# A change to a kernel

A Trainium2 kernel in Tile. Each change is traced through the code before it is run; then its result is given, and at the end why.

## The inputs

From the reference program:

~~~python
D_MODEL = 1024
BATCH = 1
SEQ = 512
DEPTH = 1
CTX_LEN = 256
GRID_W = 64
EPS = 1e-6
N_MOD = 9
D_FF = 2816
GLA_HEADS = 4
GLA_DK = D_MODEL // 8
GLA_DV = D_MODEL // 4
GLA_RANK = 16
GLA_TAU = 16.0
GLA_CHUNK = 64
DIFF_HEADS = 8
DIFF_DH = D_MODEL // 16
Q_BLOCK = 128
ROPE_BASE = 10000.0
GLA_QK = GLA_HEADS * GLA_DK
GLA_V = GLA_HEADS * GLA_DV
DIFF_QK = DIFF_HEADS * 2 * DIFF_DH
DIFF_V = DIFF_HEADS * 2 * DIFF_DH
IN_SPLITS = (GLA_QK, GLA_QK, GLA_V, GLA_V, 2 * GLA_RANK, DIFF_QK, DIFF_QK, DIFF_V, 2 * D_MODEL)
IN_COLS = 2 * GLA_QK + 2 * GLA_V + 2 * GLA_RANK + 2 * DIFF_QK + DIFF_V + 2 * D_MODEL
kernel_name = 'hybrid_gla_diffattn_macaron_dit'
_drawn_inputs = setup_inputs
def setup_inputs(seed: int = 0) -> dict:
    key = jax.random.key(seed)
    ks = jax.random.split(key, 30)
    f32 = jnp.float32
    def nrm(k, shape, scale):
        return jax.random.normal(k, shape, f32) * scale
    def gain(k, shape):
        return 1.0 + 0.02 * jax.random.normal(k, shape, f32)
    L = DEPTH
    return {
        'x': nrm(ks[0], (BATCH, SEQ, D_MODEL), 1.0),
        'c': nrm(ks[1], (BATCH, D_MODEL), 1.0),
        'ctx': nrm(ks[2], (BATCH, CTX_LEN, D_MODEL), 1.0),
        'c_ctx': nrm(ks[3], (D_MODEL,), 1.0),
        'w_ada': nrm(ks[4], (L, D_MODEL, N_MOD * D_MODEL), 0.5 * D_MODEL ** -0.5),
        'b_ada': nrm(ks[5], (L, N_MOD * D_MODEL), 0.02),
        'ffn1_norm': gain(ks[6], (L, D_MODEL)),
        'ffn1_w1': nrm(ks[7], (L, D_MODEL, D_FF), D_MODEL ** -0.5),
        'ffn1_w3': nrm(ks[8], (L, D_MODEL, D_FF), D_MODEL ** -0.5),
        'ffn1_w2': nrm(ks[9], (L, D_FF, D_MODEL), D_FF ** -0.5),
        'mix_norm': gain(ks[10], (L, D_MODEL)),
        'w_in': nrm(ks[11], (L, D_MODEL, IN_COLS), D_MODEL ** -0.5),
        'gla_gate_w2': nrm(ks[12], (L, 2, GLA_RANK, GLA_QK), GLA_RANK ** -0.5),
        'gla_gate_b': nrm(ks[13], (L, 2, GLA_QK), 0.1),
        'gla_out_norm': gain(ks[14], (L, GLA_V)),
        'diff_lambda': nrm(ks[15], (L, 4, DIFF_DH), 0.1),
        'diff_out_norm': gain(ks[16], (L, DIFF_V)),
        'w_branch_gla': nrm(ks[17], (L, GLA_V, D_MODEL), GLA_V ** -0.5),
        'w_branch_diff': nrm(ks[18], (L, DIFF_V, D_MODEL), DIFF_V ** -0.5),
        'w_out': nrm(ks[19], (L, D_MODEL, D_MODEL), D_MODEL ** -0.5),
        'ffn2_norm': gain(ks[20], (L, D_MODEL)),
        'ffn2_w1': nrm(ks[21], (L, D_MODEL, D_FF), D_MODEL ** -0.5),
        'ffn2_w3': nrm(ks[22], (L, D_MODEL, D_FF), D_MODEL ** -0.5),
        'ffn2_w2': nrm(ks[23], (L, D_FF, D_MODEL), D_FF ** -0.5),
        'final_norm': gain(ks[24], (D_MODEL,)),
    }
def setup_inputs(seed=0):
    import zlib
    import numpy as np
    out = dict(_drawn_inputs(seed))
    spreads = {}
    factors = {'ffn1_norm': 8.0,
     'mix_norm': 8.0,
     'gla_gate_w2': 2.75,
     'gla_gate_b': 8.0,
     'gla_out_norm': 25.507,
     'diff_lambda': 4.778,
     'diff_out_norm': 64.0,
     'ffn2_norm': 33.562,
     'final_norm': 8.032}
    for name, (base, spread) in spreads.items():
        noise = np.random.default_rng([zlib.crc32(name.encode()), seed]).standard_normal(out[name].shape)
        drawn = base * np.exp(spread * noise) if base else spread * noise
        out[name] = jnp.asarray(drawn.astype(out[name].dtype))
    for name, factor in factors.items():
        out[name] = (out[name] * factor).astype(out[name].dtype)
    return out
~~~

## The kernel

This version passes the check below. Parts that the changes do not touch are left out, as marked.

~~~python
import math
from contextlib import ExitStack
import numpy as np
import concourse.bass as bass
import concourse.tile as tile
from concourse import mybir
from concourse.masks import make_identity
F32 = mybir.dt.float32
F32R = mybir.dt.float32r
I32 = mybir.dt.int32
U8 = mybir.dt.uint8
AF = mybir.ActivationFunctionType
ALU = mybir.AluOpType
AX = mybir.AxisListType
PSUM = bass.MemoryType.PSUM
DRAM = bass.MemoryType.DRAM
P = 128
D = 1024
KT = D // P
TL = 512
TC = 256
T = TL + TC
# ... lines 23 to 29 stand in the diff
DH = 8
NL = 7
CK = 128
NCK = TL // CK
CW = CK + 1
PW = NCK * CW + TC + 1
C0 = NCK * CW
WPRI = 30
RB, WB = 2, 3
NH = 5
HN = TL // 2
HF = [(0, HN), (HN, HN)]
LAM_INIT = 0.8 - 0.6 * math.exp(-0.3 * 0)
V_BADA = 0
V_FFN1 = 72
V_MIX = 80
V_FFN2 = 88
# ... lines 47 to 50 left out
VW = 128
def layer(tc, a, out, dump=None, stop=None):
    nc = tc.nc
    V, S, G, PE, SY = nc.vector, nc.scalar, nc.gpsimd, nc.tensor, nc.sync
    es = ExitStack()
    def pool(name, bufs=1, **kw):
        return es.enter_context(tc.tile_pool(name=name, bufs=bufs, **kw))
# ... lines 58 to 69 left out
    def u(s):
        uid[0] += 1
        return f"{s}{uid[0]}"
# ... lines 73 to 78 left out
    V.memset(ones, 1.0)
    vec = cst.tile([P, VW], F32, name="vec")
    SY.dma_start(vec, a["vecs"])
    mods = cst.tile([P, 72, 2], F32, name="mods")
    modA = cst.tile([P, 5, KT], F32, name="modA")
    loaded = [None]
    def wload(src, w=1024, eng=None, hold=None):
        pl, n, wt = (*hold, w) if hold else (wp, WB, 1024)
        raw = wp.tile([P, 1024], F32, tag="raw", name=u("raw"), bufs=RB)
        hi = pl.tile([P, wt], F32R, tag="whi", name=u("whi"), bufs=n)
        lo = pl.tile([P, wt], F32R, tag="wlo", name=u("wlo"), bufs=n)
        with tc.high_priority(offset=WPRI):
            SY.dma_start(raw[:, :w], src)
            S.activation(hi[:, :w], raw[:, :w], AF.Copy)
            ld = (eng or V).tensor_tensor(lo[:, :w], raw[:, :w], hi[:, :w].bitcast(F32), op=ALU.subtract)
        loaded[0] = ld.ins
        return hi, lo
# ... lines 96 to 104 stand in the diff
            V.scalar_tensor_tensor(jk, w, 1.0, sc[:, i, :], op0=ALU.mult, op1=ALU.mult,
                                   accum_out=mods[:, j, i:i + 1])
    def ada_bias(m0, m1, which):
        for i in which:
            V.tensor_tensor(mods[:, m0 * 8:m1 * 8, i], mods[:, m0 * 8:m1 * 8, i],
                            vec[:, V_BADA + m0 * 8:V_BADA + m1 * 8], op=ALU.add)
    def mod_scale(dst, gv, m, i):
        V.scalar_tensor_tensor(modA[:, dst, :], mods[:, m * 8:m * 8 + 8, i], 1.0,
                               vec[:, gv:gv + KT], op0=ALU.add, op1=ALU.mult)
    def halves(ap):
        return ap.rearrange("p (t n) -> p t n", t=2)
    def newton(pool_, y, v, shp, tag):
        t = pool_.tile(shp, F32, tag=tag + "t", name=u("nt"))
        V.tensor_scalar(y.bitcast(I32), v.bitcast(I32), 1, None, op0=ALU.logical_shift_right)
        V.tensor_scalar(y.bitcast(I32), y.bitcast(I32), -1, 0x5F3759DF, op0=ALU.mult, op1=ALU.add)
        for _ in range(3):
            V.scalar_tensor_tensor(t, y, -0.5, y, op0=ALU.mult, op1=ALU.mult)
            V.tensor_tensor(t, t, v, op=ALU.mult)
            V.scalar_tensor_tensor(y, t, 1.5, y, op0=ALU.add, op1=ALU.mult)
    class Rms:
        def __init__(self, pool_, n):
            self.p, self.n, self.c = pool_, n, 0
            self.acc = pool_.tile([P, n], F32, tag="acc", name=u("acc"), bufs=2)
# ... lines 128 to 133 left out
        def add(self, ap, eng=V):
            sq = self.square()
            S.activation(sq, ap, AF.Square)
            if 1 < self.c < KT:
                eng.tensor_tensor(self.acc, self.acc, sq, op=ALU.add)
        def add2(self, ap, ap2):
# ... lines 140 to 142 left out
            G.tensor_tensor(halves(sq[:, n:]), ap2, ap2, op=ALU.mult)
# ... lines 144 to 146 left out
        def scale(self, start=None):
            nt = self.n // P
            pv = sm(u("pv"))
            with tc.issue_after(start) if start else ExitStack():
                for t in range(nt):
                    for i, q in enumerate((self.acc, self.sq)):
                        PE.matmul(pv[:, t:t + 1], q[:, t * P:(t + 1) * P], ones[:, 0:1], start=i == 0, stop=i == 1)
            v = self.p.tile([P, nt], F32, tag="rv", name=u("v"), bufs=2)
            y = self.p.tile([P, nt], F32, tag="ry", name=u("y"), bufs=2)
            V.tensor_scalar(v, pv[:, :nt], 1.0 / D, EPS, op0=ALU.mult, op1=ALU.add)
            newton(self.p, y, v, [P, nt], "nw")
            return y
        def finish(self, R, start=None, after=None):
            if not callable(R):
                R = lambda t, R=R: R[:, t * P:(t + 1) * P]
            nt = self.n // P
            y = self.scale(start)
            with tc.issue_after(after()) if after else ExitStack():
                for t in range(nt):
                    dg = self.p.tile([P, P], F32, tag="dg", name=u("dg"), bufs=3)
                    V.tensor_scalar(dg, ident, y[:, t:t + 1], None, op0=ALU.mult)
                    mm = PE.matmul(R(t), ones, dg, start=True, stop=True)
            return mm.ins
    def mod_h(pool_, x_, R, k, m, i, ai, hh, hl):
        n = x_.shape[-1]
        h = pool_.tile([P, n], F32, tag="h", name=u("h"), bufs=2)
        sh = mods[:, m * 8 + k, i:i + 1]
        V.scalar_tensor_tensor(h, x_, modA[:, ai, k:k + 1], R, op0=ALU.mult, op1=ALU.mult)
        S.activation(hh, h, AF.Identity, bias=sh)
        V.scalar_tensor_tensor(hl, h, sh, hh.bitcast(F32), op0=ALU.add, op1=ALU.subtract)
# ... lines 177 to 187 left out
    def mm_k(dst, w, h, k, segs):
        wh, wl = w
        ks = slice(k * P, (k + 1) * P)
        for o0, n in segs:
            PE.matmul(dst(o0, n), wl[:, ks], h.at(0, k, o0, n), start=(k == 0), stop=False)
        for i in (1, 0):
            for o0, n in segs:
                mm = PE.matmul(dst(o0, n), wh[:, ks], h.at(i, k, o0, n), start=False,
                               stop=(k == KT - 1 and i == 0))
        return mm.ins
    class Ffn:
        def __init__(self, w13, w2, h, segs):
            self.w13, self.w2, self.h, self.segs = w13, w2, h, segs
            self.tot = sum(n for _, n in segs)
            self.ring = {}
        def psum(self):
# ... lines 204 to 206 left out
        def up(self, f):
            pts, ds = self.psum()
            for i in range(2):
                w = wload(self.w13[f, i])
# ... lines 211 to 213 left out
        def act(self, f, pts):
            fp, parts = self.fp, [(0, self.tot)] if f < NF - 1 else HF
            s, g = [fp.tile([P, self.tot], F32, tag=t, name=u(t), bufs=2) for t in ("s", "g")]
            gh, gl = [fp.tile([P, self.tot], F32R, tag=t, name=u(t), bufs=8) for t in ("gh", "gl")]
# ... lines 218 to 220 left out
            for o0, n in parts:
                sl = slice(o0, o0 + n)
                self.mark = V.tensor_tensor(g[:, sl], s[:, sl], pts[1][:, sl], op=ALU.mult).ins
                S.activation(gh[:, sl], g[:, sl], AF.Copy)
                V.tensor_tensor(gl[:, sl], g[:, sl], gh[:, sl].bitcast(F32), op=ALU.subtract)
            self.ring[f] = (gh, gl)
        def down_w(self, f0, nf, m, eng=None, hold=None):
            off = f0 * D + m * nf * P
            return wload(self.w2[:, off:off + nf * P], nf * P, eng, hold)
        def down(self, f0, nf, m, parts, w=None):
            wh, wl = w or self.down_w(f0, nf, m)
            for x_, o0, n, gt in parts:
                pt = gm(u("dn"))
                for j in range(nf):
                    ks = slice(j * P, (j + 1) * P)
                    gh, gl = self.ring[f0 + j]
                    mm3(pt[:, :n], wh[:, ks], wl[:, ks], gh[:, o0:o0 + n], gl[:, o0:o0 + n], j == 0, j == nf - 1)
                mm = V.scalar_tensor_tensor(x_, pt[:, :n], gt, x_, op0=ALU.mult, op1=ALU.add)
            return mm.ins
        def run(self, first, parts, extra=None):
            prev = None
            for f0, nf in CHUNKS:
                for j in range(nf):
                    if f0 + j >= first:
                        self.up(f0 + j)
                    mark = self.mark
                    if j == 0 and prev is not None:
                        for m in range(KT):
                            mark = self.down(*prev, m, parts(m))
                    if extra is not None:
                        with tc.issue_after(mark):
# ... lines 252 to 266 stand in the diff
    HT = [(0, TH), (TH, TH)]
    h1 = Parts(B)
    h1.at = lambda i, k, o0, n: B[k // 4 * 2 + o0 // TH][i][:, k % 4, :]
    def psum2():
        t = [big(u("h13")) for _ in range(2)]
        return t, [(lambda o0, n, q=q: q[:, o0 // TH * 512:o0 // TH * 512 + TH]) for q in t]
    with tc.tile_pool(name="st", bufs=1) as sp_:
        scT = sp_.tile([P, KT, 32], F32, name="scT")
        V.memset(scT, 0.0)
        SY.dma_start(scT[:, :, 0:2], a["cT"])
        for k in range(0, KT, 2):
            SY.dma_start(xT[:, k:k + 2], a["x"][:, k:k + 2])
        S.activation(scT[:, :, 0:2], scT[:, :, 0:2], AF.Silu)
        xlat, xctx = xT[:, :, :, :LH], xT[:, :, :, LH:]
        r1 = Rms(sp_, T)
        for k in range(KT):
            r1.add2(xlat[:, k], xctx[:, k])
        pts, ds = psum2()
        ws = []
        R = gm(u("R")), gm(u("R"))
        ars = {}
        def ada_sum(k):
            aw = sp_.tile([P, KT, 256], F32, tag="aw", name=u("aw"), bufs=5)
            SY.dma_start(aw, a["ada01"][k])
            if k == 0:
                ws.extend(wload(w13[0, i], eng=G) for i in range(2))
            pa = sm(u("pa"))
            for kk in range(KT):
                g = 32 * (kk % 4)
                mm = PE.matmul(pa[g:g + 32, :256], scT[:, kk, :], aw[:, kk, :], start=kk < 4, stop=kk >= 4,
                               tile_position=(0, g))
            ars[k] = sp_.tile([P, 256], F32, tag="ar", name=u("ar"), bufs=3)
            S.activation(ars[k], pa[:, :256], AF.Copy)
            return mm.ins
        def ada_mods(k):
            pm = sm(u("pm"))
            for q in range(2):
                PE.transpose(pm[:, q * P:(q + 1) * P], ars[k][:, q * P:(q + 1) * P], ident)
            mt = sp_.tile([P, 2, 2], F32, tag="mt", name=u("mt"), bufs=3)
            V.tensor_reduce(mt, pm[:, :256].rearrange("p (q g i) -> p q i g", q=2, g=4)[:, :, 0:2, :], axis=AX.X,
                            op=ALU.add)
            for q in range(2):
                G.tensor_scalar(mods[:, 8 * q + k, :], mt[:, q, :],
                                vec[:, V_BADA + 8 * q + k:V_BADA + 8 * q + k + 1], None, op0=ALU.add)
            G.tensor_scalar(modA[:, 0:2, k], mods[:, 8 + k, :], 1.0, vec[:, V_FFN1 + k:V_FFN1 + k + 1],
                            op0=ALU.add, op1=ALU.mult)
        def ahead():
            ada_sum(0)
            ada_mods(0)
            return ada_sum(1)
        def tok(k):
            for i, (x_, R_) in enumerate(((xlat[:, k], R[0]), (xctx[:, k], R[1][:, :TC]))):
                V.scalar_tensor_tensor(x_, x_, modA[:, i, k:k + 1], halves(R_), op0=ALU.mult, op1=ALU.mult)
                S.activation(x_, x_, AF.Identity, bias=mods[:, k, i:i + 1])
# ... lines 321 to 332 stand in the diff
            if k + 2 < KT:
                with tc.issue_after(mark):
# ... lines 335 to 341 stand in the diff
        gh, gl = ring[f]
        s, p1, p3 = sums()[:, :T].rearrange("p (t n) -> p t n", t=2), *[q.rearrange("p (t n) -> p t n", t=2)[:, :, :TH] for q in pts]
        S.activation(s, p1, AF.Silu)
        V.tensor_tensor(s, s, p3, op=ALU.mult)
        S.activation(gh, s, AF.Copy)
        V.tensor_tensor(gl, s, gh.bitcast(F32), op=ALU.subtract)
    def sums():
        return sf.tile([P, D], F32, tag="Y", name=u("Y"), bufs=1)
    ring = {}
    def new_g(f):
        ring[f] = tuple(rg.tile([P, 2, TH], F32R, tag=t, name=u(t), bufs=4) for t in ("gh", "gl"))
    new_g(0)
# ... lines 354 to 376 stand in the diff
    adp = ada_es.enter_context(tc.tile_pool(name="adp", bufs=1, side="right"))
    sr = ada_es.enter_context(tc.tile_pool(name="sr", bufs=1, side="right"))
    sc = adp.tile([P, 2, D], F32, name="sc")
    SY.dma_start(sc[:, 0, :], a["c"].to_broadcast([P, D]))
# ... lines 381 to 399 stand in the diff
        return hi, lo
    def ring_w(raw):
        return split_w(raw, *(wp.tile([P, 1024], F32R, tag=t, name=u(t), bufs=WB) for t in ("whi", "wlo")))
    def prep(p, i):
        X = wp.tile([P, 1024], F32, tag="raw", name=u("raw"), bufs=RB)
        L = sf.tile([P, 1024], F32, tag="L", name=u("L"), bufs=1)
        A = sf.tile([P, 512], F32, tag="A", name=u("A"), bufs=1)
        Y = sums()
        l, r = slice(0, 512), slice(512, 1024)
        with tc.high_priority(offset=WPRI):
            SY.dma_start(X[:, l], w13[2 * p, i][:, l])
            SY.dma_start(A, w13[2 * p + 1, i][:, l])
            SY.dma_start(L[:, r], w13[2 * p + 1, i][:, r])
            SY.dma_start(L[:, l], w13[2 * p, i][:, r])
            V.tensor_tensor(X[:, r], A, L[:, r], op=ALU.add)
            V.tensor_tensor(Y[:, l], X[:, l], X[:, r], op=ALU.add)
            V.tensor_tensor(Y[:, r], X[:, l], A, op=ALU.add)
            V.tensor_tensor(A, Y[:, l], L[:, l], op=ALU.add)
            return ring_w(X), ring_w(Y), L, A
    def late(w):
        with tc.high_priority(offset=WPRI):
            return split_w(w[2], spare[1], spare[2]), split_w(w[3], spare[0][:, :512], spare[0][:, 512:])
    def prod(dst, w, c0, op, first):
        for k in range(4):
            ks = slice(c0 + k * P, c0 + (k + 1) * P)
            hi, lo = w[0][:, ks], w[1][:, ks]
            bh, bl = op[0][:, k, :], op[1][:, k, :]
            PE.matmul(dst, lo, bh, start=first and k == 0, stop=False, skip_group_check=True)
            PE.matmul(dst, hi, bl, start=False, stop=False, skip_group_check=True)
            mm = PE.matmul(dst, hi, bh, start=False, stop=k == 3, skip_group_check=True)
        return mm.ins
# ... lines 431 to 437 stand in the diff
        def out(q, c, neg, add=None, psum=None):
            f, h = 2 * p + q // 2, q % 2
            sq = s[:, q, :]
            if i == 0:
                if psum is None:
                    V.tensor_tensor(sq, c, add, op=ALU.add)
                return S.activation(sq, sq if psum is None else psum, AF.Silu, scale=-1.0 if neg else 1.0)
            if psum is None:
                V.tensor_tensor(c, c, add, op=ALU.add)
            src = c if psum is None else psum
            if neg:
# ... lines 449 to 491 stand in the diff
        return wload(w2d[:, off:off + nf * P], nf * P, eng, hold)
    LAT, CTX = (slice(0, LH), TL), (slice(LH, TH), TC)
    def down(f0, nf, w, c0, seg):
        (sl, n), (wh, wl) = seg, w
        pt = gm(u("dn"))
        o_ = halves(pt[:, :n])
# ... lines 498 to 530 stand in the diff
    mod_scale(3, V_MIX, 4, 1)
    mod_scale(4, V_FFN2, 7, 0)
    if dump is not None and "mods" in dump:
        V.memset(mods[:, 40:, 1], 0.0)
    dbg("mods", mods)
    xp = xs1.enter_context(tc.tile_pool(name="xp", bufs=1, side="right"))
    xl = xp.tile([P, KT, TL], F32, name="xl")
    xc = xp.tile([P, KT, TC], F32, name="xc")
    n2_es = ExitStack()
    n2 = n2_es.enter_context(tc.tile_pool(name="n2", bufs=1, side="right"))
    rl, rc = Rms(n2, TL), Rms(n2, TC)
    dnw, held = ffn_es.enter_context(tc.tile_pool(name="dnw", bufs=1)), []
    with tc.high_priority(offset=WPRI):
        for m in range(KT):
            SY.dma_start(halves(xl[:, m, :]), xs[:, m, :, :LH])
# ... lines 546 to 552 stand in the diff
        down_last(w, LAT, xl[:, m, :], gate[:, 0, m:m + 1])
        held += [w] * (m < NH)
        rl.add(xl[:, m, :])
    R2 = big(u("R"))
    rl.finish(R2)
    hx = new_h()
    for m in range(KT):
        w = held[m] if m < NH else down_w(*CHUNKS1[-1], m, G)
        down_last(w, CTX, xc[:, m, :], gate[:, 1, m:m + 1])
        rc.add(xc[:, m, :], G)
        mod_h(n2, xl[:, m, :], R2[:, :TL], m, 3, 0, 2, *[hx.at(q, m, 0, TL) for q in range(2)])
    dbg("x1", xl)
    dbg("c1", xc)
    ffn_es.close()
    if stop == "ffn1":
        n2_es.close()
        xs1.close()
        es.close()
# ... lines 571 to 574 left out
    def gemm_lat(blks, eng=None):
        ws = [wload(a["win"][b], eng=eng) for b in blks]
        pts = [gm(u("pl")) for _ in blks]
# ... lines 578 to 581 left out
    def mgate(pool_, tag, j, eng=None):
        pt, = gemm_lat([49 + j], eng)
        t = pool_.tile([P, TL], F32, tag=tag, name=u("mg"), bufs=2)
        S.activation(t, pt, AF.Tanh, scale=0.5)
        SY.dma_start(mgd[j], t)
    yp_es = ExitStack()
    ydp = yp_es.enter_context(tc.tile_pool(name="ydp", bufs=1))
    yD = ydp.tile([P, DH, TL], F32, tag="y0", name="yD")
    def gemm_fm(blk):
        w = wload(a["win"][blk])
        pl = gm(u("pl"))
        pc = sm(u("pc"))
        for k in range(KT):
            mm_k(lambda o0, n: pl if o0 == 0 else pc[:, :n], w, hx, k, [(0, TL), (TL, TC)])
        return pl, pc
    def tm_items(blk, nt, consume):
        w = []
        def item(t2):
            if not w:
                w.extend(wload(a["win"][blk + i]) for i in range(2))
            pt = gm(u("ptm"))
            for t in (t2, t2 + 1):
                o_ = pt[:, (t - t2) * 256:(t - t2 + 1) * 256]
                for k in range(KT):
                    wh, wl = w[k // 4]
# ... lines 607 to 609 left out
                    PE.matmul(o_, tl, wh[:, cs], start=f, stop=False)
                    PE.matmul(o_, th, wl[:, cs], start=False, stop=False)
                    PE.matmul(o_, th, wh[:, cs], start=False, stop=l)
            consume(t2, pt)
        return [lambda t2=t2: item(t2) for t2 in range(0, nt, 2)]
    def weave(gen, items):
        items = list(items)
        for _ in gen:
            if items:
                items.pop(0)()
# ... lines 620 to 622 left out
    with tc.tile_pool(name="lmp", bufs=1) as lp:
# ... lines 624 to 631 left out
        V.scalar_tensor_tensor(nlam, lam2[:, 1:2], -LAM_INIT, lam2[:, 0:1], op0=ALU.add, op1=ALU.subtract)
    with tc.tile_pool(name="dqp", bufs=1) as dq:
# ... lines 634 to 636 left out
        def rope(src, dst, scale):
# ... lines 638 to 640 left out
            V.scalar_tensor_tensor(t1, src, scale, cs_t[:, 0, :], op0=ALU.mult, op1=ALU.mult)
            V.scalar_tensor_tensor(sw, sw, scale, cs_t[:, 1, :], op0=ALU.mult, op1=ALU.mult)
# ... lines 643 to 645 left out
        def diff_q(pl):
            qh = dq.tile([P, TL], F32R, tag="qh", name=u("qh"), bufs=1)
            QQ = dq.tile([P, 2, 2, TL], F32R, tag="QQ", name=u("QQ"), bufs=3)
            qr = rope(pl, None, 0.125)
            S.activation(qh, qr, AF.Copy)
            V.tensor_tensor(qr, qr, qh.bitcast(F32), op=ALU.subtract)
# ... lines 652 to 657 left out
        def diff_k(blk):
            pl, pc = gemm_fm(blk)
            kr = dp.tile([P, T], F32, tag="kr", name=u("kr"), bufs=1)
            kh = dp.tile([P, T], F32R, tag="kh", name=u("kh"), bufs=1)
            KK = dp.tile([P, 2, T], F32R, tag="KK", name=u("KK"), bufs=3)
            S.activation(kr[:, TL:], pc[:, :TC], AF.Copy)
            rope(pl, kr[:, :TL], 1.0)
            S.activation(kh, kr, AF.Copy)
            V.tensor_tensor(kr, kr, kh.bitcast(F32), op=ALU.subtract)
            for c in range(2):
                r, o_ = slice(c * 64, (c + 1) * 64), slice((1 - c) * 64, (2 - c) * 64)
                SY.dma_start(KK[r, c, :].bitcast(F32), kh[r, :].bitcast(F32))
                SY.dma_start(KK[o_, c, :].bitcast(F32), kr[r, :])
            return KK
        def diff_items(un, st):
            b0 = un * 6
            def fq(hh):
                st[f"q{hh}"] = diff_q(gemm_lat([b0 + hh])[0])
            def fk(hh):
                st[f"k{hh}"] = diff_k(b0 + 2 + hh)
            def fv0():
                st["v"] = tuple(dp.tile([P, 6, 256], F32R, tag=t, name=u(t), bufs=2) for t in ("vh", "vl"))
            def ev(t2, pt):
                vh, vl = st["v"]
                p2 = pt.rearrange("p (a b) -> p a b", a=2)
                S.activation(vh[:, t2:t2 + 2, :], p2, AF.Copy)
                V.tensor_tensor(vl[:, t2:t2 + 2, :], p2, vh[:, t2:t2 + 2, :].bitcast(F32), op=ALU.subtract)
# ... lines 685 to 688 left out
        def attend(un, st):
            vh, vl = st["v"]
            def score(i):
# ... lines 692 to 694 left out
                e = dp.tile([P, 2, T], F32, tag="e", name=u("e"), bufs=2)
                st4 = dp.tile([P, 6], F32, tag="st4", name=u("st4"), bufs=4)
                for c in range(2):
                    sp = big(u("S"))
                    for q in (1, 0):
                        for n0, n1 in ((0, TL), (TL, T)):
                            PE.matmul(sp[:, n0:n1], QQ[:, q, c, qs], KK[:, c, n0:n1], start=q == 1, stop=q == 0)
                    V.reduce_max(st4[:, c:c + 1], sp[:, :T], axis=AX.X, negate=True)
                    S.activation(e[:, c, :], sp[:, :T], AF.Exp, bias=st4[:, c:c + 1],
# ... lines 704 to 706 left out
                S.activation(e[:, 0, :], e[:, 0, :], AF.Copy, scale=st4[:, 4:5])
# ... lines 708 to 711 left out
            def flip(i, e):
# ... lines 713 to 716 left out
                for j in range(6):
                    PE.transpose(tp[:, j * P:(j + 1) * P], e[:, 0, j * P:(j + 1) * P], ident)
                tv = tp[:, :T].rearrange("p (a b) -> p a b", a=6)
                asl = slice((i % 2) * P, (i % 2 + 1) * P)
                S.activation(ah[:, :, asl], tv, AF.Copy)
                V.tensor_tensor(al[:, :, asl], tv, ah[:, :, asl].bitcast(F32), op=ALU.subtract)
            def value(i2):
                ah, al = aT[i2]
                hh, half = i2 // 2, i2 % 2
                op = sm(u("o"))
                es_ = slice(hh * P, (hh + 1) * P)
                for j in range(6):
                    mm3(op[:, :256], vh[:, j, es_], vl[:, j, es_], ah[:, j, :], al[:, j, :], j == 0, j == 5)
                S.activation(yD[:, un * 2 + hh, half * 256:(half + 1) * 256], op[:, :256], AF.Copy)
# ... lines 731 to 743 left out
        df_es = ExitStack()
        st = {}
        for hh, pl in enumerate(gemm_lat([0, 1], G)):
            st[f"q{hh}"] = diff_q(pl)
        mgate(dq, "t1", 0, G)
        mgate(dq, "t1", 1, G)
        Rc = R2[:, TL:T]
# ... lines 751 to 753 left out
        n2_es.close()
        xs1.close()
        dp = df_es.enter_context(tc.tile_pool(name="dfp", bufs=1))
# ... lines 757 to 759 left out
        for un in range(1, 4):
            nst = {}
            weave(attend(un - 1, st), diff_items(un, nst))
            st = nst
        vD = cst.tile([P, DH, 4], F32, name="vD")
        def head_sums(un):
            pv = sm(u("pvd"))
            for hd in (2 * un, 2 * un + 1):
                sq = dq.tile([P, TL], F32, tag="t1", name=u("sqd"), bufs=2)
                S.activation(sq, yD[:, hd, :], AF.Square)
                for t in range(4):
                    c = hd % 2 * 4 + t
                    PE.matmul(pv[:, c:c + 1], sq[:, t * P:(t + 1) * P], ones[:, 0:1], start=True, stop=True)
            V.tensor_scalar(vD[:, 2 * un:2 * un + 2, :], pv[:, :8].rearrange("p (h t) -> p h t", h=2), 1.0 / 128, EPS,
                            op0=ALU.mult, op1=ALU.add)
        its = [lambda j=j: mgate(dq, "t1", j) for j in range(2, 10)]
        for un in range(3):
            its.insert(2 + 2 * un, lambda un=un: (its_mg.pop(0)(), head_sums(un)))
        its_mg = [its.pop(k) for k in (7, 5, 3)]
        weave(attend(3, st), its)
        head_sums(3)
        df_es.close()
    dbg("oD", yD)
    ygp = yp_es.enter_context(tc.tile_pool(name="ygp", bufs=1))
    yG = ygp.tile([P, KT, TL], F32, tag="y1", name="yG")
    gc_es = ExitStack()
    gcp = gc_es.enter_context(tc.tile_pool(name="gcp", bufs=1))
    msk = gcp.tile([P, NL, P], U8, name="msk")
    gG = gcp.tile([P, KT], F32, name="gG")
    V.tensor_scalar(gG, vec[:, V_GLA:V_GLA + KT], 0.5, None, op0=ALU.mult)
# ... lines 790 to 792 left out
    gi = gc_es.enter_context(tc.tile_pool(name="gip", bufs=1))
    bs = {}
    def split(yhl, y):
        for k in range(KT):
            S.activation(yhl[0][:, k, :], y[:, k, :], AF.Copy)
            V.tensor_tensor(yhl[1][:, k, :], y[:, k, :], yhl[0][:, k, :].bitcast(F32), op=ALU.subtract)
    def branch(br, j, th, yhl):
        z = bs["z"][:, j, :]
        SY.dma_start(th, mgd[br * 8 + j])
        w = wload(a["wbr"][br * 8 + j])
# ... lines 803 to 807 left out
        else:
            V.scalar_tensor_tensor(th, th, 1.0, pt, op0=ALU.add, op1=ALU.mult)
            V.tensor_tensor(z, z, th, op=ALU.add)
            S.activation(zh[:, j, :], z, AF.Copy)
            V.tensor_tensor(zl[:, j, :], z, zh[:, j, :].bitcast(F32), op=ALU.subtract)
    lr_es = ExitStack()
    lp = lr_es.enter_context(tc.tile_pool(name="lrp", bufs=1, side="right"))
# ... lines 815 to 819 left out
    mskf, w2f, lrf = scr[:, :NL * P], scr[:, 1024:2048], scr[:, 2048:2048 + T]
    SY.dma_start(mskf, a["msk"].rearrange("p l t -> p (l t)"))
    SY.dma_start(w2f, a["gw2"])
    pl, pc = gemm_fm(48)
# ... lines 824 to 826 left out
    for t in range(4):
        PE.transpose(ry[0:8, t * P:(t + 1) * P], yr[:, :, t], ident)
    rh = gi.tile([P, TL], F32R, tag="y", name="ryh", bufs=1)[0:8, :]
    rl_ = gi.tile([P, T], F32R, tag="k", name="ryl", bufs=2)[0:8, :TL]
    S.activation(rh, ry[0:8, :], AF.Copy)
    V.tensor_tensor(rl_, ry[0:8, :], rh.bitcast(F32), op=ALU.subtract)
    gD = lp.tile([P, DH], F32, name="gD")
    V.tensor_scalar(gD, vec[:, V_DIFF:V_DIFF + DH], 1.0 - LAM_INIT, None, op0=ALU.mult)
    def head_norm(hd):
        R = sm(u("Rd"))
        PE.matmul(R, selb[:, hd, :], rl_, start=True, stop=False)
        PE.matmul(R, selb[:, hd, :], rh, start=False, stop=True)
        V.scalar_tensor_tensor(yD[:, hd, :], yD[:, hd, :], gD[:, hd:hd + 1], R, op0=ALU.mult, op1=ALU.mult)
    w2h = lp.tile([P, 1024], F32R, name="w2h")
    S.activation(w2h, w2f, AF.Copy)
    V.tensor_tensor(w2h[64:128, :], w2f[64:128, :], w2h[64:128, :].bitcast(F32), op=ALU.subtract)
    lrs = lp.tile([P, T], F32R, name="lrs")
    S.activation(lrf[:, :TL], pl, AF.Copy)
    S.activation(lrf[:, TL:], pc[:, :TC], AF.Copy)
    S.activation(lrs, lrf, AF.Copy)
    for q in (1, 3):
        r = slice(q * 32, q * 32 + 32)
        V.tensor_tensor(lrs[r, :], lrf[r, :], lrs[r, :].bitcast(F32), op=ALU.subtract)
    G.tensor_copy(msk, mskf.rearrange("p (l t) -> p l t", l=NL))
    abs_ = {}
    def gate_exp(hd):
        for d in range(2):
            z = big(u("z"))
            wsl = slice(d * 512 + hd * P, d * 512 + (hd + 1) * P)
            PE.matmul(z[:, :TL], w2h[:, wsl], lrs[:, :TL], start=True, stop=True)
            PE.matmul(z[:, TL:T], w2h[:, wsl], lrs[:, TL:], start=True, stop=True)
            gb = vec[:, V_GB + d * 4 + hd:V_GB + d * 4 + hd + 1]
            ab = abs_[hd, d] = lp.tile([P, T], F32, tag="ab", name=u("ab"), bufs=8)
            pd = pres[:, hd, d, :]
            S.activation(ab, z[:, :T], AF.Abs, bias=gb)
            V.tensor_scalar(lat(pd)[:, :, 1:], z[:, :TL].rearrange("p (c t) -> p c t", t=CK), gb, 0.0,
                            op0=ALU.add, op1=ALU.min)
            V.tensor_scalar(pd[:, C0 + 1:], z[:, TL:T], gb, 0.0, op0=ALU.add, op1=ALU.min)
            ge = S.activation(ab, ab, AF.Exp, scale=-1.0).ins
            G.memset(lat(pd)[:, :, 0:1], 0.0)
            G.memset(pd[:, C0:C0 + 1], 0.0)
        return ge
    def gate_sum(hd):
        for d in range(2):
            pd, ab = pres[:, hd, d, :], abs_[hd, d]
            for s0, o0, n in [(c * CK, c * CW + 1, CK) for c in range(NCK)] + [(TL, C0 + 1, TC)]:
                w_ = pd[:, o0:o0 + n]
                V.tensor_tensor_scan(w_, w_, ab[:, s0:s0 + n], 0.0, op0=ALU.add, op1=ALU.subtract)
    def gla_items(hd):
        b0 = 24 + hd * 6
        st = {}
        def fq():
            st["q"] = gi.tile([P, TL], F32, tag="q", name=u("q"), bufs=2)
            S.activation(st["q"], gemm_lat([b0])[0], AF.Copy, scale=float(128 ** -0.5))
        def fk():
            k = st["k"] = gi.tile([P, T], F32, tag="k", name=u("k"), bufs=2)
            pl, pc = gemm_fm(b0 + 1)
            S.activation(k[:, :TL], pl, AF.Copy)
            S.activation(k[:, TL:], pc[:, :TC], AF.Copy)
# ... lines 886 to 889 left out
        def ev(t2, pt):
            S.activation(st["v"][:, t2:t2 + 2, :], pt.rearrange("p (a b) -> p a b", a=2), AF.Copy)
        def eg(t2, pt):
            p2 = pt.rearrange("p (a b) -> p a b", a=2)
            th = gi.tile([P, 2, 256], F32, tag="y", name=u("th"), bufs=1)
            S.activation(th, p2, AF.Tanh, scale=0.5)
            V.scalar_tensor_tensor(st["sg"][:, t2:t2 + 2, :], th, 1.0, p2, op0=ALU.add, op1=ALU.mult)
# ... lines 897 to 908 left out
    with tc.issue_after(ge):
# ... lines 910 to 917 left out
    lr_es.close()
    with tc.tile_pool(name="glp", bufs=1) as gp:
        IT = 1.0 / 16.0
        def gla_core(hd, st, tail):
            q, k, v, sg = (st[n] for n in ('q', 'k', 'v', 'sg'))
            pf, pb = pres[:, hd, 0, :], pres[:, hd, 1, :]
            lf, lb = lat(pf), lat(pb)
# ... lines 925 to 943 left out
            def keys(d):
                order = list(range(NCK)) if d == 0 else list(range(NCK - 1, -1, -1))
# ... lines 946 to 950 left out
            def states(d):
                order = list(range(NCK)) if d == 0 else list(range(NCK - 1, -1, -1))
# ... lines 953 to 1006 left out
            def outs(hf):
# ... lines 1008 to 1010 left out
                ss = gp.tile([P, 2], F32, tag="ss", name=u("ss"), bufs=2)
                vv = gp.tile([P, 2], F32, tag="vv", name=u("vv"), bufs=2)
                rr = gp.tile([P, 2], F32, tag="rr", name=u("rr"), bufs=2)
                for c in range(2):
                    ch = 2 * hf + c
                    o_ = op[:, c, :]
# ... lines 1017 to 1027 left out
            def flips(hf):
# ... lines 1029 to 1035 left out
                for et in range(2):
                    S.activation(yG[:, 2 * hd + et, hs], tp[:, et * 256:(et + 1) * 256], AF.Copy,
                                 scale=gG[:, 2 * hd + et:2 * hd + et + 1])
# ... lines 1039 to 1059 left out
        tail = []
# ... lines 1061 to 1091 left out
    with tc.tile_pool(name="brp", bufs=1, side="right") as bp:
# ... lines 1093 to 1106 left out
    def w_out(h, m):
# ... lines 1108 to 1111 left out
        for k in range(KT):
            mm = mm_k(lambda o_, n_: pt[:, :n_], w, Parts((zh, zl)), k, [(o0, n)])
# ... lines 1114 to 1117 left out
    def norm3(h, start, after):
        o0, n = HF[h]
        R = sm(u("R3"))
# ... lines 1121 to 1124 left out
    def up_half(f, h):
        w, _, ds = up2[f]
        for k in range(KT):
            for i in range(2):
                mm = mm_k(ds[i], w[i], f2.h, k, [HF[h]])
# ... lines 1130 to 1149 left out
    with tc.tile_pool(name="ffn2", bufs=1) as fp:
# ... lines 1151 to 1159 left out
        for o0, n in HF:
# ... lines 1161 to 1168 left out
            if o0:
                tok = [big(u("tok")) for _ in range(n // P)]
                def flip(ks):
                    for k in ks:
                        for t, pt in enumerate(tok):
                            mm = PE.transpose(pt[:, k * P:(k + 1) * P], xg[:, k, o0 + t * P:o0 + (t + 1) * P], ident)
# ... lines 1175 to 1186 left out
            R = sm(u("Rf"))
# ... lines 1188 to 1269 left out
~~~

## The check

Each version is built for the chip and then run in the instruction-level simulator with its race detector on. The run must end, and the outputs must be finite and agree with the reference within bounds. A version can fail by a data race, a semaphore race, a deadlock, NaN or inf, wrong values, a read of memory that it has not written, or a refusal by the build. The simulator fills memory that was never written with NaN and refuses most reads of bytes that still belong to an earlier tile. Tile gives a tile its slot at its first write; tiles of one tag take their slots in the order in which the code first writes them, while other ready work may be reordered; a deadlock over slots is found when the kernel is built.

## Change 1, to the kernel above

~~~diff
--- before.py
+++ after.py
@@ -23,7 +23,7 @@
 FF = 2816
 NF = FF // P
 CHUNKS = [(0, 6), (6, 6), (12, 5), (17, 5)]
-CHUNKS1 = [(f, 2) for f in range(0, 18, 2)] + [(18, 4)]
+CHUNKS1 = [(0, 2)] + [(f, 4) for f in range(2, NF, 4)]
 TH, LH, CH = T // 2, TL // 2, TC // 2
 EPS = 1e-6
 GH = 4
@@ -96,9 +96,9 @@
     def mm3(out_, wh, wl, xh, xlo, first, last):
         PE.matmul(out_, wl, xh, start=first, stop=False)
         PE.matmul(out_, wh, xlo, start=False, stop=False)
-        PE.matmul(out_, wh, xh, start=False, stop=last)
+        return PE.matmul(out_, wh, xh, start=False, stop=last).ins
     def ada_dot(pool_, junk, sc, j, which):
-        w = pool_.tile([P, D], F32, tag="adaw", name=u("adaw"), bufs=2)
+        w = pool_.tile([P, D], F32, tag="adaw", name=u("adaw"), bufs=4)
         SY.dma_start(w, a["ada"][j - 16])
         for i in which:
             jk = junk()
@@ -252,15 +252,16 @@
                             extra(f0 + j)
                 prev = (f0, nf)
     gate = cst.tile([P, 4, KT], F32, name="gate")
-    xs1, th_es, xt_es = ExitStack(), ExitStack(), ExitStack()
-    thp = th_es.enter_context(tc.tile_pool(name="thp", bufs=1, side="right"))
+    xs1, xt_es, ffn_es, sf_es = ExitStack(), ExitStack(), ExitStack(), ExitStack()
+    bp1 = xt_es.enter_context(tc.tile_pool(name="bp1", bufs=1, side="right"))
     xT = xt_es.enter_context(tc.tile_pool(name="xtp", bufs=1, side="right")).tile([P, KT, 2, TH], F32, name="xT")
+    sp0 = ffn_es.enter_context(tc.tile_pool(name="sp0", bufs=1))
     QN = 4 * TH
     homes = [hp.tile([P, KT * TL], F32R, tag=t, name=u(t)) for t in ("hH", "hL", "hC")]
     def quads(t):
         return [t[:, i * QN:(i + 1) * QN].rearrange("p (k n) -> p k n", k=4) for i in range(2)]
     B = {q: quads(t) for q, t in zip((0, 2, 3), homes)}
-    B[1] = [thp.tile([P, 4, TH], F32R, tag="s", name=u("b1"), bufs=2) for _ in range(2)]
+    B[1] = [pl.tile([P, 4, TH], F32R, tag="s", name=u("b1"), bufs=1) for pl in (sp0, bp1)]
     spare = [t[:, 2 * QN:] for t in homes]
     xs = dr.tile([P, KT, 2, TH], F32, name="xs")
     w13 = a["f1w13"]
@@ -321,12 +322,13 @@
             for t in range(2):
                 hh, hl = (h1.at(i, k, t * TH, TH) for i in range(2))
                 S.activation(hh, xT[:, k, t], AF.Copy)
-                V.tensor_tensor(hl, xT[:, k, t], hh.bitcast(F32), op=ALU.subtract)
+                last = V.tensor_tensor(hl, xT[:, k, t], hh.bitcast(F32), op=ALU.subtract)
+            return last.ins
         with tc.issue_after(r1.finish(lambda t: R[t // 4][:, (t % 4) * P:(t % 4 + 1) * P], after=ahead)):
             ada_mods(1)
             mark = ada_sum(2)
         for k in range(KT):
-            tok(k)
+            tdone = tok(k)
             with tc.issue_after(mark):
                 for i in range(2):
                     mark = mm_k(ds[i], ws[i], h1, k, HT)
@@ -335,7 +337,6 @@
                     ada_mods(k + 2)
                     if k + 3 < KT:
                         mark = ada_sum(k + 3)
-    ffn_es, sf_es = ExitStack(), ExitStack()
     rg = ffn_es.enter_context(tc.tile_pool(name="ring", bufs=1))
     sf = sf_es.enter_context(tc.tile_pool(name="sf", bufs=1))
     def act_pair(f, pts):
@@ -354,23 +355,24 @@
     act_pair(0, pts)
     new_g(1)
     pts, ds = psum2()
-    w1s = [wload(w13[1, i], eng=G) for i in range(2)]
+    w1s = [wload(w13[1, i]) for i in range(2)]
     q_ = [xT[:, 4 * (q // 2):4 * (q // 2) + 4, q % 2, :] for q in range(4)]
-    Tq = [[pl.tile([P, 4, TH], F32R, tag=f"T{q}", name=u("T")) for pl in (thp, sf)] for q in range(4)]
+    Tq = [[sf.tile([P, 4, TH], F32R, tag=f"T{q}{i}", name=u("T")) for i in range(2)] for q in range(4)]
     def split_q(i):
         S.activation(Tq[i][0], q_[i], AF.Copy)
         V.tensor_tensor(Tq[i][1], q_[i], Tq[i][0].bitcast(F32), op=ALU.subtract)
     for i in range(2):
         for k in range(KT):
             mark = mm_k(ds[i], w1s[i], h1, k, HT)
-    V.tensor_tensor(q_[0], q_[0], q_[1], op=ALU.subtract)
-    V.tensor_tensor(q_[1], q_[3], q_[1], op=ALU.subtract)
-    V.scalar_tensor_tensor(q_[3], q_[0], -1.0, q_[3], op0=ALU.mult, op1=ALU.subtract)
-    split_q(0)
-    V.scalar_tensor_tensor(q_[2], q_[3], -1.0, q_[2], op0=ALU.mult, op1=ALU.subtract)
-    split_q(3)
-    split_q(1)
-    split_q(2)
+    with tc.issue_after(tdone):
+        V.tensor_tensor(q_[0], q_[0], q_[1], op=ALU.subtract)
+        split_q(0)
+        V.tensor_tensor(q_[1], q_[3], q_[1], op=ALU.subtract)
+        V.scalar_tensor_tensor(q_[3], q_[0], -1.0, q_[3], op0=ALU.mult, op1=ALU.subtract)
+        split_q(3)
+        split_q(1)
+        V.scalar_tensor_tensor(q_[2], q_[3], -1.0, q_[2], op0=ALU.mult, op1=ALU.subtract)
+        split_q(2)
     act_pair(1, pts)
     xt_es.close()
     ada_es = ExitStack()
@@ -381,19 +383,15 @@
     SY.dma_start(sc[:, 1, :], a["c_ctx"].to_broadcast([P, D]))
     S.activation(sc, sc, AF.Silu)
     pairs, ones_ = list(range(16, 40)), list(range(40, 72))
-    def more_ada():
-        if pairs:
-            for j in pairs[:2]:
-                ada_dot(adp, sums, sc, j, (0, 1))
-                if j < 24:
-                    G.tensor_scalar(mods[:, j, :], mods[:, j, :], vec[:, V_BADA + j:V_BADA + j + 1], None,
-                                    op0=ALU.add)
-                    G.tensor_scalar(gate[:, 0:2, j - 16], mods[:, j, :], 0.5, None, op0=ALU.mult)
-            del pairs[:2]
-        else:
-            for j in ones_[:4]:
-                ada_dot(adp, sums, sc, j, (0,))
-            del ones_[:4]
+    def more_ada(n):
+        while n > 0 and (pairs or ones_):
+            both = bool(pairs)
+            j = (pairs or ones_).pop(0)
+            ada_dot(adp, sums, sc, j, (0, 1) if both else (0,))
+            n -= 1 + both
+            if j < 24:
+                G.tensor_scalar(mods[:, j, :], mods[:, j, :], vec[:, V_BADA + j:V_BADA + j + 1], None, op0=ALU.add)
+                G.tensor_scalar(gate[:, 0:2, j - 16], mods[:, j, :], 0.5, None, op0=ALU.mult)
     def split_w(raw, hi, lo):
         S.activation(hi, raw, AF.Copy)
         V.tensor_tensor(lo, raw, hi.bitcast(F32), op=ALU.subtract)
@@ -431,7 +429,11 @@
     ss = {}
     def small(tag):
         return sr.tile([P, TH], F32, tag=tag, name=u(tag), bufs=1)
-    def unit(p, i, w, fills, nxt):
+    order = [mark]
+    def seq(f, *args):
+        with tc.issue_after(order[0]):
+            order[0] = f(*args)
+    def unit(p, i, w, fills, nxt, tail, ada):
         t = big(u("st"))
         pa, pf, pe = t[:, :TH], t[:, 512:512 + TH], sm(u("pe"))[:, :TH]
         X, Y = w[0], w[1]
@@ -449,43 +451,49 @@
                 V.scalar_tensor_tensor(sq, src, -1.0, sq, op0=ALU.mult, op1=ALU.mult)
             else:
                 V.tensor_tensor(sq, sq, src, op=ALU.mult)
+            if f not in ring:
+                new_g(f)
             gh, gl = (g[:, h, :] for g in ring[f])
             S.activation(gh, sq, AF.Copy)
             V.tensor_tensor(gl, sq, gh.bitcast(F32), op=ALU.subtract)
         if i == 0:
-            s = ss[p] = thp.tile([P, 4, TH], F32, tag="s", name=u("s"), bufs=2)
-            new_g(2 * p)
-            new_g(2 * p + 1)
+            ss[p] = sp0.tile([P, 4, TH], F32, tag="s", name=u("s"), bufs=1)
         s = ss[p]
-        L, S4 = late(w)
-        prod(pa, X, 0, B[0], True)
+        seq(prod, pa, X, 0, B[0], True)
         c1 = small("c1")
         S.activation(c1, pa, AF.Copy)
-        prod(pf, X, 512, Tq[0], True)
-        prod(pa, Y, 0, Tq[3], False)
+        seq(prod, pf, X, 512, Tq[0], True)
+        tail()
+        L, S4 = late(w)
+        seq(prod, pa, Y, 0, Tq[3], False)
         c2 = small("c2")
         S.activation(c2, pa, AF.Copy)
-        for f in fills[:len(fills) // 2]:
-            f()
+        def p2():
+            seq(prod, pe, L, 0, B[2], True)
+            out(0, c1, False, pe)
+        def end():
+            seq(prod, pa, L, 512, Tq[2], False)
+            out(2, None, True, psum=pa)
+            seq(prod, pf, S4, 0, B[3], False)
+            out(1, c2, False, pf)
+        now = len(fills) if i else len(fills) // 2
+        for f in fills[:now]:
+            seq(f)
         if not fills:
-            prod(pe, L, 0, B[2], True)
-            out(0, c1, False, pe)
-        prod(pa, Y, 512, Tq[1], False)
+            p2()
+        seq(prod, pa, Y, 512, Tq[1], False)
         c3 = small("c3")
         S.activation(c3, pa, AF.Copy)
-        for f in fills[len(fills) // 2:]:
-            f()
+        for f in fills[now:]:
+            seq(f)
         nw = prep(*nxt) if nxt else None
         out(3, c3, True, pf)
-        more_ada()
-        prod(pa, L, 512, Tq[2], False)
-        out(2, None, True, psum=pa)
-        if fills:
-            prod(pe, L, 0, B[2], True)
-            out(0, c1, False, pe)
-        prod(pf, S4, 0, B[3], False)
-        out(1, c2, False, pf)
-        return nw
+        more_ada(ada)
+        if not fills:
+            return nw, end
+        p2()
+        end()
+        return nw, lambda: None
     w2d = a["f1w2"]
     def down_w(f0, nf, m, eng=None, hold=None):
         off = f0 * D + m * nf * P
@@ -498,33 +506,37 @@
         for j in range(nf):
             ks = slice(c0 + j * P, c0 + (j + 1) * P)
             gh, gl = (g[:, :, sl] for g in ring[f0 + j])
-            mm3(o_, wh[:, ks], wl[:, ks], gh, gl, j == 0, j == nf - 1)
-        return o_
-    def down_add(p, m, wd):
-        if m % 4 == 0:
-            wd[0] = wload(w2d[:, 2 * p * D + m * 256:2 * p * D + (m + 4) * 256])
+            mm = mm3(o_, wh[:, ks], wl[:, ks], gh, gl, j == 0, j == nf - 1)
+        return o_, mm
+    def down_add(c, m, wd):
+        f0, nf = CHUNKS1[c]
+        mw = 8 // nf
+        if m % mw == 0:
+            wd[0] = wload(w2d[:, f0 * D + m * nf * P:f0 * D + (m + mw) * nf * P])
         y = sr.tile([P, 2, TH], F32, tag="yd", name=u("yd"), bufs=2)
         for i, seg in enumerate((LAT, CTX)):
-            S.activation(y[:, :, seg[0]], down(2 * p, 2, wd[0], m % 4 * 256, seg), AF.Copy, scale=gate[:, i, m:m + 1])
+            o_, mm = down(f0, nf, wd[0], m % mw * nf * P, seg)
+            S.activation(y[:, :, seg[0]], o_, AF.Copy, scale=gate[:, i, m:m + 1])
         G.dma_start(xs[:, m], y, accum_op=ALU.add)
+        return mm
     units = [(p, i) for p in range(1, NF // 2) for i in range(2)]
-    w = prep(*units[0])
+    w, tail = prep(*units[0]), lambda: None
     SY.dma_start(xs, a["x"])
     wd = [None]
-    downs = [(p, m) for p in range(NF // 2 - 2) for m in range(KT)]
+    fill = {2 + i: (0, i) for i in range(2)}
+    fill.update({4 * c + i: (c, i) for c in range(1, 5) for i in range(2)})
     for n, un in enumerate(units):
-        if n in (1, 2):
-            more_ada()
-        fills = [lambda d=d: down_add(*d, wd) for d in downs[:(0, 4, 8)[min(n, 2)] if n < 3 else 4]]
-        del downs[:len(fills)]
-        w = unit(*un, w, fills, units[n + 1] if n + 1 < len(units) else None)
-    assert not downs
+        fills = [lambda c=fill[n][0], m=4 * fill[n][1] + j: down_add(c, m, wd) for j in range(4)] if n in fill else []
+        ada = 0 if n == 0 else 4 if n < 4 else 9 if fills else 0
+        if n == 2:
+            more_ada(4)
+        w, tail = unit(*un, w, fills, units[n + 1] if n + 1 < len(units) else None, tail, ada)
+    tail()
     assert not pairs and not ones_
     ada_bias(3, 5, (0, 1))
     ada_bias(5, 9, (0,))
     ada_es.close()
     sf_es.close()
-    th_es.close()
     V.tensor_scalar(gate[:, 2, :], mods[:, 40:48, 0], 0.5, None, op0=ALU.mult)
     V.tensor_scalar(gate[:, 3, :], mods[:, 64:72, 0], 0.5, None, op0=ALU.mult)
     mod_scale(2, V_MIX, 4, 0)
@@ -546,7 +558,7 @@
         for m in range(KT):
             SY.dma_start(halves(xc[:, m, :]), xs[:, m, :, LH:])
     def down_last(w, seg, x_, gt):
-        o_ = down(*CHUNKS1[-1], w, 0, seg)
+        o_, _ = down(*CHUNKS1[-1], w, 0, seg)
         V.scalar_tensor_tensor(halves(x_), o_, gt, halves(x_), op0=ALU.mult, op1=ALU.add)
     for m in range(KT):
         w = down_w(*CHUNKS1[-1], m, hold=(dnw, NH) if m < NH else None)
~~~

### Trace

1. The diff, hunk by hunk:
   - `CHUNKS1` becomes (0,2),(2,4),(6,4),(10,4),(14,4),(18,4).
   - `mm3` returns its last matmul; tag `adaw` goes from 2 to 4 slots.
   - Pool `thp` goes: `B[1]` moves to `sp0` (left, `ffn_es`) and `bp1` (right, `xt_es`).
   - `tok` returns its last subtract, kept as `tdone`; the `ffn_es, sf_es` line moves up.
   - `w1s` splits on V; `Tq` sits wholly in `sf` under eight tags; the `q_` arithmetic is reordered under `issue_after(tdone)`.
   - `more_ada(n)` takes a budget, and its calls move.
   - `unit` gains `tail`, `ada` and the `seq` chain; `new_g` moves into `out`; the last products of a unit without fills become `end`, run in the next unit.
   - `down` returns a pair; `down_add` takes a chunk; the driver loop has a `fill` table; `down_last` unpacks.

2. Do the chunks cover FF? NF = 2816/128 = 22. range(2,22,4) is 2, 6, 10, 14, 18, so 2+20 = 22 blocks, and the last chunk (18,4) is unchanged. In `down_add`, `mw = 8 // nf` is 4 or 2, so each load is mw·nf·128 = 1024 columns, which fits `wload`. How the host packs `f1w2` is in omitted lines, so nothing is concluded about that.

3. Is B[1] still needed when `s` takes the single `sp0` slot? `B[1]` is read only through `h1.at`, by the subtract in `tok` and by the matmuls for `ws` and `w1s`. `prod` takes `B[0]`, `B[2]`, `B[3]` and `Tq`. The first write of `ss[1]` is in `out` of unit 0, later in code than those matmuls, and both tiles hold 4·384·4 = 6144 bytes. The `bp1` half closes with `xt_es`, after its readers. This closes on Tile's release, which depends on all accessors.

4. Does the reordered `q_` arithmetic give the same values? q0 becomes q0−q1, then q1 becomes q3−q1 with q3 still old, then q3 becomes −q0−q3, then q2 becomes −q3−q2. The inputs match the removed lines, and each `split_q` follows its own final value.

5. Can the deferred `end` lose its operands? Take unit 0, which has no fills. `end` reads `L` and `S4` (in `spare`), `pa`, `pf`, `c2` and `s`, besides `Tq[2]` and `B[3]`, which no unit rewrites. In unit 1, `tail()` comes before `late(w)`, which rewrites `spare`, and before the new `c2`. The new `c1` written earlier is not read by `end`. `prep` rewrites only the `sf` tiles `L`, `A` and `Y` and ring weights, whose reads by `late` and `prod` come earlier. For unit 1 into unit 2, the new `s` is first written in `out`, after `tail()`. Two `big` tiles then live at once, as in `psum2()`. Each operand survives.

6. Do four ring slots suffice? Block f takes its slot at its first `out` write.
   - n=1 (p=1): f=2,3 join 0,1, giving four tiles.
   - n=3 (p=2, i=1): `now = len(fills)`, so chunk 0's last downs precede `out(3, ...)`, which calls `new_g(5)`; 0 and 1 are free.
   - n=5 (p=3): chunk 1 (f=2..5) ends its downs at n=4,5 before `new_g(7)`.
   - n=17 (p=9): chunk 4 (14..17) ends before 19 and 18; n=19 adds 21 and 20.
   The count never exceeds four, and the fills precede the new writes on the `seq` chain, so no slot cycle appears.

7. Does `more_ada` empty its lists? `n -= 1 + both` takes 2 per pair. Budget 4 gives two pairs, and budget 9 gives five (9, 7, 5, 3, 1). Calls: n=1, two pairs; before n=2, two; inside n=2, two; inside n=3, two; n=4, 5 and 8, five each, making 23. At n=9 one pair and 7 singles run; n=12 and 13 take 9 each; n=16 takes 7. That is 24 pairs and 32 singles, so `assert not pairs and not ones_` holds.

8. The total is right, but is each gate column written before its use? `down_add` reads it as

   `S.activation(y[:, :, seg[0]], o_, AF.Copy, scale=gate[:, i, m:m + 1])`

   and the only writer of columns 0:2 is in `more_ada`:

   `G.tensor_scalar(gate[:, 0:2, j - 16], mods[:, j, :], 0.5, None, op0=ALU.mult)`.

   Column m therefore needs j = 16+m. In code order:
   - n=0: `ada = 0`; nothing.
   - n=1: no fills; inside the unit j=16,17, columns 0,1.
   - `if n == 2: more_ada(4)`: j=18,19, columns 2,3.
   - n=2: `fill[2]` is (0,0), so m=0..3. All four columns are ready. After the fills, `more_ada(ada)` does j=20,21, columns 4,5.
   - n=3: `fill[3]` is (0,1), so m=4..7. There is no call before this unit. With i=1, all four fills run at `for f in fills[:now]`; m=4 and m=5 find their columns. m=6 and m=7 do not: j=22,23 come only with `more_ada(ada)`, after `out(3, c3, True, pf)`, later in the same unit.

9. Can anything repair that? `gate = cst.tile([P, 4, KT], ...)` is followed by no memset, and the printed lines between it and the loop write it only through `more_ada`. The later writes to columns 2 and 3 of the middle axis come after the loop. Tile orders accesses by code order: the read at m=6 comes before the write for j=22, so that write is held behind the read as a write after read. No schedule can move the producer first. The removed driver ran `more_ada` inside unit 0, before and inside unit 1, and before unit 2: eight pairs before its first down. The new driver has six by the time it needs eight.

10. What does the machine do with it? `gate[:, 0, 6:7]` in SBUF is a [128,1] pointer scale, a legal operand per the Trainium skill's ScalarE page, and holds bytes that nothing wrote. The simulator has filled them with NaN. If the read itself were let through, y for m=6 would be NaN and `G.dma_start(xs[:, m], y, accum_op=ALU.add)` would add it into `xs`, then `xl` and the output.

11. Remaining places, briefly. The `wd` loads stay paired with their use: mw=2 aligns with the two fills on either side of `prod(pa, Y, 512, ...)`, and mw=4 with one unit. `tdone`, `mark` and `order[0]` are instructions of the engines they chain. `ada_dot`'s two extra slots add 2·4096 bytes per partition on the right; with other pool sizes unseen, no space total can be formed.

12. Forecast: the build is expected to go through, since step 9 leaves only a legal order. The fault met first, certain on every schedule, is in unit n=3: the scale for m=6 is read from `gate` bytes that were never written. NaN in the outputs would be its consequence, so the read of unwritten memory ranks ahead of it.

Verdict before the run: it reads memory that it has not written, or goes out of bounds (chance of passing: 4 in 100).

### Result

The version read memory that it had not written, or went out of bounds.

~~~text
RuntimeError: Attempt to read data for sbuf tensor gate_80 (id: 11) accessed memory that's uninitialized
~~~

## Trying a fix

Step 8 found this fault: the message's `gate_80` is the tile `gate`, whose columns 6 and 7 unit n=3 reads before j=22,23 write them. A repair must trace those two pairs before `unit(3)`. A second early `more_ada(4)` does that and keeps the deferred tails and fills.

~~~diff
--- before.py
+++ after.py
@@ -529,5 +529,5 @@
         fills = [lambda c=fill[n][0], m=4 * fill[n][1] + j: down_add(c, m, wd) for j in range(4)] if n in fill else []
         ada = 0 if n == 0 else 4 if n < 4 else 9 if fills else 0
-        if n == 2:
+        if n in (2, 3):
             more_ada(4)
         w, tail = unit(*un, w, fills, units[n + 1] if n + 1 < len(units) else None, tail, ada)
~~~

Pairs j=16 to 23 are now traced before `unit(3)`, so all eight columns precede the reads. Before n=4 the budget is 20 of 80; 9 at each of n=4,5,8,9,12,13 leaves at most 6 for n=16, so the assertion holds. The extra call takes `Y` between two `prep` uses, as at n=2, and adds no tile tag. What weighs against it is code after unit 3 that the first run never reached, and the unseen packing of `f1w2`. Chance of passing: 85 in 100.

The patched version passed the check.

The patch cures the fault: the run bears out that j=22 and 23 were what unit 3 lacked; the patched version was not run on a chip. It keeps the deferred tails and the fills, and gives up only the later place of some pairs and singles.

"must trace those two pairs before `unit(3)`" is too strong: a call inside unit 3, ahead of the downs m=6 and 7, would also serve.

## Why change 1 failed

The rule that decides is in the code: the reading line precedes the writing line, and Tile keeps that order as a write after a read.

The removed driver ran two pairs inside unit 0, two before and two inside unit 1, and two before unit 2, always ahead of the downs that needed them.

On a chip (not run) the scale would be whatever bytes stood in that SBUF, and the result would be wrong.

The trace in hindsight. Step 8 decided it, with step 9 closing the way out.

False in step 9: "eight pairs before its first down". The removed driver gave unit 1 four fills, so four pairs preceded the first down; eight preceded the downs m=4..7 in unit 2.

False in step 5: "rewrites only the `sf` tiles"; `prep` also writes `X`, tag `raw` in `wp`, which `end` does not read.

False in step 11: two fills "on either side" holds for units with i=0; with i=1 all four come before that `prod`.

Not exact in step 6: the new ring writes in `out` are not on the `seq` chain, which links tensor-engine work; in unit 3 the write in `out(3, c3, True, pf)` follows the fills through `c3`, which is copied from the `prod` that `seq` puts behind them.

Step 7's totals recount correctly. The NaN path of step 10 was not run. The pass of the patched version supports the checks on ring slots and deferred tails. Packing of `f1w2` and total space rested on left-out lines.

To carry over. When a change reschedules a budgeted producer loop, list for each consumer which items have been emitted before it in code order; a correct total at the end does not show that each column was written before its first read.
